# A change to a kernel

A Trainium2 kernel in Tile. Each change is traced through the code before it is run; then its result is given, and at the end why.

## The inputs

From the reference program:

~~~python
D_MODEL = 1024
BATCH = 1
SEQ = 512
DEPTH = 2
D_MIX = D_MODEL
N_MIXERS = 4
D_GROUP = D_MIX // N_MIXERS
HEAD_DIM = 64
N_HEADS = D_GROUP // HEAD_DIM
CONF_KERNEL = 31
SHORT_KERNEL = 3
POOL_WINDOWS = (2, 4, 8, 16)
POOL_GROUP = D_GROUP // len(POOL_WINDOWS)
CHUNK = 128
D_FF = 2816
N_IN_PIECES = 8
D_IN = N_IN_PIECES * D_GROUP
FFN_RESIDUAL = 0.5
EPS = 1e-6
kernel_name = "hybrid_macaron_parallel_conv_pool_gmlp"
_first_inputs = setup_inputs
_narrow_inputs = setup_inputs
~~~

The reference program's inputs, by name, type and shape:

~~~text
x: float32 [1, 512, 1024]
ffn1_norm: float32 [2, 1024]
ffn1_w1: float32 [2, 1024, 2816]
ffn1_w3: float32 [2, 1024, 2816]
ffn1_w2: float32 [2, 2816, 1024]
mix_norm: float32 [2, 1024]
w_in: float32 [2, 1024, 2048]
conf_conv_w: float32 [2, 31, 256]
conf_conv_b: float32 [2, 256]
conf_ln_g: float32 [2, 256]
conf_ln_b: float32 [2, 256]
sconv_w: float32 [2, 3, 256]
pool_w: float32 [2, 4, 64, 64]
pool_scale: float32 [2, 256]
gmlp_ln_g: float32 [2, 256]
gmlp_ln_b: float32 [2, 256]
gmlp_w_s: float32 [2, 4, 128, 128]
gmlp_b_s: float32 [2, 4, 128]
w_out: float32 [2, 1024, 1024]
ffn2_norm: float32 [2, 1024]
ffn2_w1: float32 [2, 1024, 2816]
ffn2_w3: float32 [2, 1024, 2816]
ffn2_w2: float32 [2, 2816, 1024]
final_norm: float32 [1024]
~~~

## The kernel

This version passes the check below.

~~~python
from contextlib import ExitStack
import numpy as np
import concourse.bass as bass
import concourse.tile as tile
from concourse import mybir
from concourse._compat import with_exitstack
from concourse.masks import make_identity
F32 = mybir.dt.float32
F32R = mybir.dt.float32r
AF = mybir.ActivationFunctionType
ALU = mybir.AluOpType
P = 128
T = 512
D = 1024
KD = D // P
DFF = 2816
KF = DFF // P
KH = KF // 2
DEPTH = 2
EPS = 1e-6
TAPS = 31
NB = T // P
WARM = 40
SUB = [(0, 2), (2, 2), (4, 2), (6, 2), (8, 2), (10, 1)]
MIX_ORDER = (4, 5, 2, 3, 6, 7)
C_CW = 0
C_CB = C_CW + 2 * TAPS
C_CG = C_CB + 2
C_CBB = C_CG + 2
C_SW = C_CBB + 2
C_PS = C_SW + 6
C_LAYER = C_PS + 2
C_IW = DEPTH * C_LAYER
C_R16 = C_IW + 2
C_ALL = C_R16 + 32
@with_exitstack
def trunk(ctx: ExitStack, tc: tile.TileContext, x, par, gains, tab, w13, w2, wi, wg, wo, out):
    nc = tc.nc
    V, S, G, PE = nc.vector, nc.scalar, nc.gpsimd, nc.tensor
    const = ctx.enter_context(tc.tile_pool(name="const", bufs=1))
    acts = ctx.enter_context(tc.tile_pool(name="acts", bufs=1))
    wts = ctx.enter_context(tc.tile_pool(name="wts", bufs=4))
    tmp = ctx.enter_context(tc.tile_pool(name="tmp", bufs=2))
    small = ctx.enter_context(tc.tile_pool(name="small", bufs=2))
    psm = ctx.enter_context(tc.tile_pool(name="psm", bufs=8, space=bass.MemoryType.PSUM))
    mean_w = const.tile([P, P], F32, name="mean_w")
    V.memset(mean_w, 1.0 / 256.0)
    ones = const.tile([P, 4], F32, name="ones")
    V.memset(ones, 1.0)
    expo = const.tile([P, 4], F32, name="expo")
    V.memset(expo, -0.5)
    warm = const.tile([P, 4], F32, name="warm")
    S.activation(warm, ones, AF.Silu)
    xt = [acts.tile([P, D], F32, name=f"x{b}", tag=f"x{b}") for b in range(NB)]
    def load_gain(i):
        g = tmp.tile([P, D], F32, tag="gain", name=f"gain{i}", bufs=1)
        nc.sync.dma_start(g, gains[i])
        return g
    for b in (2, 3):
        nc.sync.dma_start(xt[b], x[b])
    first_gain = load_gain(0)
    ident = const.tile([P, P], F32, name="ident")
    make_identity(nc, ident)
    def bank(name, shape=(P, T)):
        return psm.tile(list(shape), F32, tag="ps", name=name)
    def load(src, shape, name):
        raw = wts.tile(list(shape), F32, tag="raw", name=f"raw_{name}", bufs=4)
        nc.sync.dma_start(raw, src)
        return raw
    def split_w(raw, shape, name, pool=None, tags=("whi", "wlo")):
        pool = pool or wts
        hi = pool.tile(list(shape), F32R, tag=tags[0], name=f"whi_{name}")
        S.copy(hi, raw)
        lo = pool.tile(list(shape), F32R, tag=tags[1], name=f"wlo_{name}")
        V.tensor_tensor(lo, raw, hi.bitcast(F32), ALU.subtract)
        return hi, lo
    def load_w(src, ncol, name):
        return split_w(load(src, (P, ncol), name), (P, ncol), name)
    def mm3(ps, sh, sl, mh, ml, first, last, more=False):
        PE.matmul(ps, sh, mh, start=first, stop=False, skip_group_check=more)
        PE.matmul(ps, sh, ml, start=False, stop=False, skip_group_check=more)
        PE.matmul(ps, sl, mh, start=False, stop=last, skip_group_check=more)
    def rsqrt(v, n, name):
        y = small.tile([P, n], F32, tag=f"ry{n}", name=f"ry_{name}")
        G.tensor_tensor(y, v, expo[:, 0:n], ALU.pow)
        return y
    class Norm:
        def __init__(self, name, index):
            self.name, self.index = name, index
            self.ss, self.xn = {}, {}
            self.gain = None
            self.hi = self.lo = None
        def square(self, b, c):
            with tc.high_priority(offset=400):
                if b not in self.ss:
                    self.ss[b] = small.tile([P, 2], F32, tag="ss", name=f"ss_{self.name}{b}", bufs=4)
                sq = tmp.tile([P, T], F32, tag="sq", name=f"sq_{self.name}{b}{c}", bufs=1)
                S.activation(
                    sq, xt[b][:, c * T : (c + 1) * T], AF.Square, scale=1.0 / 32.0,
                    accum_out=self.ss[b][:, c : c + 1],
                )
        def scale(self, b):
            with tc.high_priority(offset=400):
                if self.gain is None:
                    self.gain = first_gain if self.index == 0 else load_gain(self.index)
                v = small.tile([P, 1], F32, tag="nv", name=f"nv_{self.name}{b}", bufs=4)
                ss = self.ss[b]
                V.tensor_scalar(v, ss[:, 0:1], ss[:, 1:2], EPS, ALU.add, ALU.add)
                y = rsqrt(v, 1, f"{self.name}{b}")
                xn = tmp.tile([P, D], F32, tag="xn", name=f"xn_{self.name}{b}")
                V.scalar_tensor_tensor(xn, xt[b], y, self.gain, ALU.mult, ALU.mult)
                self.xn[b] = xn
        def turn(self, b):
            with tc.high_priority(offset=400):
                if self.hi is None:
                    self.hi = [acts.tile([P, 4, T], F32R, tag=f"gh{q}", name=f"gh{q}_{self.name}") for q in range(2)]
                    self.lo = [acts.tile([P, 4, T], F32R, tag=f"gl{q}", name=f"gl{q}_{self.name}") for q in range(2)]
                s = slice(b * P, (b + 1) * P)
                for q in range(2):
                    ps = bank(f"pt_{self.name}{b}{q}", (P, 4, P))
                    for k in range(4):
                        c = (4 * q + k) * P
                        PE.transpose(ps[:, k], self.xn[b][:, c : c + P], ident)
                    S.copy(self.hi[q][:, :, s], ps)
                    V.tensor_tensor(self.lo[q][:, :, s], ps, self.hi[q][:, :, s].bitcast(F32), ALU.subtract)
        def h(self, k):
            return self.hi[k // 4][:, k % 4]
        def l(self, k):
            return self.lo[k // 4][:, k % 4]
        def last(self, b):
            self.scale(b)
            nc.sync.dma_start(out[b], self.xn[b])
    HALF = (slice(0, 256), slice(256, 512))
    def up(f, nrm, turns, name):
        a = [
            [acts.tile([P, n, T], F32, tag=f"a{h}{j}", name=f"a{h}{j}_{name}") for j, (_, n) in enumerate(SUB)]
            for h in range(2)
        ]
        s1, s2 = [], []
        def sums(j):
            n = SUB[j][1]
            a11, a21 = a[0][j][:, :, HALF[0]], a[0][j][:, :, HALF[1]]
            a22 = a[1][j][:, :, HALF[1]]
            t1 = acts.tile([P, n, 256], F32, tag=f"S{j}", name=f"s1_{name}{j}")
            V.tensor_tensor(t1, a21, a22, ALU.subtract)
            t2 = acts.tile([P, n, 256], F32, tag=f"U{j}", name=f"s2_{name}{j}")
            V.tensor_tensor(t2, t1, a11, ALU.subtract)
            V.tensor_tensor(a21, a11, a21, ALU.subtract)
            s1.append(t1)
            s2.append(t2)
        def out_of(p1, p3, h, j, i, k):
            sg = tmp.tile([P, T], F32, tag="sg", name=f"sg_{name}{k}", bufs=2)
            S.activation(sg, p1, AF.Silu)
            V.tensor_tensor(a[h][j][:, i], p3, sg, ALU.mult)
        order = [(h, j, i) for j, (_, n) in enumerate(SUB) for h in range(2) for i in range(n)]
        heads = []
        for h, j, i in order[:2]:
            k = h * KH + SUB[j][0] + i
            ps = [bank(f"p{e}_{name}{k}") for e in (1, 3)]
            w = [load_w(w13[f, k, e], D, f"{name}{'ab'[e]}{k}") for e in range(2)]
            heads.append((h, j, i, k, ps, w))
        for r in (1, 0):
            for _, _, _, _, ps, w in heads:
                for e in range(2):
                    for k in range(KD):
                        c = slice(k * P, (k + 1) * P)
                        mm3(
                            ps[e][:, HALF[r]], w[e][0][:, c], w[e][1][:, c],
                            nrm.h(k)[:, HALF[r]], nrm.l(k)[:, HALF[r]], k == 0, k == KD - 1,
                        )
            if r == 1:
                turns()
        for h, j, i, k, ps, _ in heads:
            out_of(ps[0], ps[1], h, j, i, k)
        for h, j, i in order[2:]:
            kf = h * KH + SUB[j][0] + i
            ps = []
            for e in range(2):
                w = load_w(w13[f, kf, e], D, f"{name}{'ab'[e]}{kf}")
                p = bank(f"p{2 * e + 1}_{name}{kf}")
                for k in range(KD):
                    c = slice(k * P, (k + 1) * P)
                    mm3(p, w[0][:, c], w[1][:, c], nrm.h(k), nrm.l(k), k == 0, k == KD - 1)
                ps.append(p)
            out_of(ps[0], ps[1], h, j, i, kf)
            if h == 1 and i == SUB[j][1] - 1:
                sums(j)
        return a, s1, s2
    def down(f, a, s1, s2, nxt, name, end=False):
        tt = [acts.tile([P, 4, T], F32, tag=("gh0", "gh1", "gl0")[q], name=f"tt{q}_{name}") for q in range(3)]
        def tview(j):
            n = SUB[j][1]
            return tt[j // 2][:, (j % 2) * 2 : (j % 2) * 2 + n]
        def piece(r, c, j, m):
            k, n = SUB[j]
            return load(w2[f, r, c, :, k : k + n], (P, n, T), f"{name}{m}{j}")
        def wsplit(raw, j, m):
            return split_w(raw, (P, SUB[j][1], T), f"{name}{m}{j}")
        def asplit(src, j, m):
            n = SUB[j][1]
            hi = acts.tile([P, n, 256], F32R, tag="ah", name=f"ah_{name}{m}{j}", bufs=6)
            S.copy(hi, src)
            lo = acts.tile([P, n, 256], F32R, tag="al", name=f"al_{name}{m}{j}", bufs=6)
            V.tensor_tensor(lo, src, hi.bitcast(F32), ALU.subtract)
            return hi, lo
        def product(banks, j, av, wv, more=False, tiles=(0, 1)):
            n = SUB[j][1]
            for t in tiles:
                ts = slice(t * P, (t + 1) * P)
                for i in range(n):
                    mm3(
                        banks[t], av[0][:, i, ts], av[1][:, i, ts], wv[0][:, i], wv[1][:, i],
                        not more and j == 0 and i == 0, j == len(SUB) - 1 and i == n - 1, more,
                    )
        def add(r, c, t, ps, sign):
            b = 2 * r + t
            xs = xt[b][:, c * T : (c + 1) * T]
            with tc.high_priority(offset=400):
                V.scalar_tensor_tensor(xs, ps, 0.5 * sign, xs, ALU.mult, ALU.add)
        def quarter(r, h, j):
            return a[h][j][:, :, HALF[r]]
        J = range(len(SUB))
        Z = [bank(f"pz{t}_{name}") for t in range(2)]
        X = [bank(f"px{t}_{name}") for t in range(2)]
        for j in J:
            b11 = piece(0, 0, j, "a")
            av, wv = asplit(quarter(0, 0, j), j, "a"), wsplit(b11, j, "a")
            product(X, j, av, wv)
            b12 = piece(0, 1, j, "b")
            V.tensor_tensor(tview(j), b11, b12, ALU.add)
            av, wv = asplit(s1[j], j, "b"), wsplit(tview(j), j, "b")
            product(Z, j, av, wv)
        for t in range(2):
            add(0, 0, t, X[t], 1)
            add(1, 1, t, Z[t], 1)
        Q = [bank(f"pq{t}_{name}") for t in range(2)]
        for j in J:
            b12, b22 = piece(0, 1, j, "c"), piece(1, 1, j, "d")
            V.tensor_tensor(b12, b12, b22, ALU.add)
            av, wv = asplit(quarter(1, 0, j), j, "c"), wsplit(b12, j, "c")
            product(Q, j, av, wv)
            V.tensor_tensor(tview(j), tview(j), b22, ALU.add)
            av, wv = asplit(s2[j], j, "d"), wsplit(tview(j), j, "d")
            product(X, j, av, wv, True)
        for t in range(2):
            add(1, 1, t, Q[t], -1)
            add(0, 1, t, X[t], -1)
            add(1, 0, t, X[t], 1)
            add(1, 1, t, X[t], -1)
            nxt.square(2 + t, 1)
        W = [bank(f"pw{t}_{name}") for t in range(2)]
        for j in J:
            b21 = piece(1, 0, j, "e")
            av, wv = asplit(quarter(0, 1, j), j, "e"), wsplit(b21, j, "e")
            V.tensor_tensor(s2[j], s2[j], quarter(0, 1, j), ALU.add)
            product(W, j, av, wv)
            V.tensor_tensor(tview(j), tview(j), b21, ALU.add)
            av, wv = asplit(quarter(1, 1, j), j, "f"), wsplit(tview(j), j, "f")
            product(Q, j, av, wv, True)
        for t in range(2):
            add(1, 0, t, Q[t], 1)
            nxt.square(2 + t, 0)
            if end:
                nxt.last(2 + t)
            else:
                nxt.scale(2 + t)
        for t in range(2):
            add(0, 0, t, W[t], 1)
            nxt.square(t, 0)
        held = []
        for j in J:
            b22 = piece(1, 1, j, "g")
            av, wv = asplit(s2[j], j, "g"), wsplit(b22, j, "g")
            if j < 4:
                product(Z, j, av, wv, True)
            else:
                held.append((j, av, wv))
            if j == 3 and not end:
                for t in range(2):
                    nxt.turn(2 + t)
        for t in range(2):
            for j, av, wv in held:
                product(Z, j, av, wv, True, (t,))
            add(0, 1, t, Z[t], 1)
            nxt.square(t, 1)
            if end:
                nxt.last(t)
            else:
                nxt.scale(t)
    def ffn(f, nrm, nxt, name, turns, end=False):
        down(f, *up(f, nrm, turns, name), nxt, name, end)
    class Scratch:
        def __init__(self, nm):
            self.nm = nm
            self.f32 = [f"S{j}" for j in range(5)] + [f"U{j}" for j in range(5)] + ["ah"] * 6 + ["al"] * 6
            self.pairs = {F32: ["a13", "a14"], F32R: [f"a0{j}" for j in range(5)] + [f"a1{j}" for j in range(3)]}
            self.half = {F32: None, F32R: None}
        def __call__(self, name, dt=F32, shape=(P, T)):
            if dt == F32 and self.f32:
                tag = self.f32.pop(0)
                return acts.tile(list(shape), F32, tag=tag, name=name, bufs=6 if tag in ("ah", "al") else 1)
            if self.half[dt] is None:
                pair = acts.tile([P, 2, T], dt, tag=self.pairs[dt].pop(0), name=f"pair_{name}")
                self.half[dt] = pair[:, 1]
                flat = pair[:, 0]
            else:
                flat = self.half[dt]
                self.half[dt] = None
            if len(shape) == 3:
                flat = flat.rearrange("p (a b) -> p a b", a=shape[1])
            return flat
    def mixers(l, nrm, nxt, turns):
        base = l * C_LAYER
        nm = f"L{l}"
        scratch = Scratch(nm)
        def col(c):
            return pt[:, c : c + 1]
        tg, tw, tp = (scratch(f"tab{i}_{nm}") for i in range(3))
        ws = scratch(f"ws_{nm}", shape=(P, 4, P))
        for i, t in enumerate((tg, tw, tp)):
            nc.sync.dma_start(t, tab[l, i])
        G.affine_select(
            ws, tw.rearrange("p (h t) -> p h t", t=P),
            pattern=[[0, 4], [1, P]], compare_op=ALU.is_ge, fill=0.0, base=0, channel_multiplier=-1,
        )
        def proj_w(mt):
            return load_w(wi[l, mt], D, f"{nm}i{mt}")
        def proj_mm(p, w, c=slice(0, T)):
            for k in range(KD):
                ks = slice(k * P, (k + 1) * P)
                mm3(p[:, c], w[0][:, ks], w[1][:, ks], nrm.h(k)[:, c], nrm.l(k)[:, c], k == 0, k == KD - 1)
        def proj(mt):
            w = proj_w(mt)
            p = bank(f"pi_{nm}{mt}")
            proj_mm(p, w)
            return p
        wgt = load_w(wg[l, :, 0:D], D, f"{nm}g0"), load_w(wg[l, :, D : 2 * D], D, f"{nm}g1")
        vn = [None, None]
        def values(bp):
            pv = bank(f"pgv_{nm}{bp}", (P, 2, 256))
            for bb in range(2):
                b = 2 * bp + bb
                bs = slice(b * P, (b + 1) * P)
                for k in range(KD):
                    w = wgt[k // 4]
                    c = slice((k % 4) * 256, (k % 4 + 1) * 256)
                    mm3(pv[:, bb, :], nrm.h(k)[:, bs], nrm.l(k)[:, bs], w[0][:, c], w[1][:, c], k == 0, k == KD - 1)
            vt = scratch(f"gv_{nm}{bp}", shape=(P, 2, 256))
            st = small.tile([P, 2, 6], F32, tag="bst", name=f"bst_{nm}{bp}")
            mv = small.tile([P, 2, 2], F32, tag="bmv", name=f"bmv_{nm}{bp}")
            var = small.tile([P, 2], F32, tag="bva", name=f"bva_{nm}{bp}")
            for bb in range(2):
                V.bn_stats(st[:, bb], pv[:, bb])
                V.bn_aggr(mv[:, bb], st[:, bb])
            V.tensor_scalar_add(var, mv[:, :, 1], EPS)
            rs = rsqrt(var, 2, f"gl_{nm}{bp}")
            V.scalar_tensor_tensor(var, mv[:, :, 0], -1.0, rs, ALU.mult, ALU.mult)
            for bb in range(2):
                S.activation(
                    vt[:, bb], pv[:, bb], AF.Identity, bias=var[:, bb : bb + 1], scale=rs[:, bb : bb + 1]
                )
            V.tensor_tensor(vt, vt, tg[:, None, 0:256].broadcast_to([P, 2, 256]), ALU.mult)
            V.tensor_tensor(vt, vt, tg[:, None, 256:512].broadcast_to([P, 2, 256]), ALU.add)
            vn[bp] = vt
        ya = []
        def gated(j, pg, pv):
            g = scratch(f"cg_{nm}{j}")
            S.activation(g, pg, AF.Sigmoid)
            v = scratch(f"cv_{nm}{j}")
            V.tensor_tensor(v, pv, g, ALU.mult)
            ya.append((v, g))
        values(1)
        wgate, wval = proj_w(2), proj_w(0)
        pg, pv = bank(f"pi_{nm}2"), bank(f"pi_{nm}0")
        proj_mm(pg, wgate, HALF[1])
        proj_mm(pv, wval, HALF[1])
        turns()
        proj_mm(pg, wgate, HALF[0])
        proj_mm(pv, wval, HALF[0])
        gated(0, pg, pv)
        pg = proj(3)
        gated(1, pg, proj(1))
        values(0)
        mix = {}
        def pool(j):
            pp = proj(10 + j)
            xp = scratch(f"px_{nm}{j}")
            S.copy(xp, pp)
            bufs = [scratch(f"pw_{nm}{j}{i}") for i in range(2)]
            cur = xp
            for i, w in enumerate((1, 2) if j == 0 else (1, 2, 4, 8)):
                nx = bufs[i % 2]
                if i < (1 if j == 0 else 3):
                    S.copy(nx[:, 0:w], cur[:, 0:w])
                    V.tensor_tensor(nx[:, w:], cur[:, w:], cur[:, : T - w], ALU.add)
                else:
                    S.copy(nx[0:64], cur[0:64])
                    S.copy(nx[64:P, 0:w], cur[64:P, 0:w])
                    V.tensor_tensor(nx[64:P, w:], cur[64:P, w:], cur[64:P, : T - w], ALU.add)
                cur = nx
            d = bufs[0]
            n = slice(0, 16)
            V.tensor_tensor(d[:, n], cur[:, n], pt[:, C_R16 + 16 * j : C_R16 + 16 * j + 16], ALU.mult)
            V.tensor_tensor(d[:, n], d[:, n], xp[:, n], ALU.subtract)
            V.scalar_tensor_tensor(d[:, 16:], cur[:, 16:], col(C_IW + j), xp[:, 16:], ALU.mult, ALU.subtract)
            return d
        def pooled(j, d):
            py = bank(f"py_{nm}{j}")
            PE.matmul(py, tp[:, 256 + j * P : 256 + (j + 1) * P], d, start=True, stop=True)
            hi = scratch(f"yc_{nm}{j}h", F32R)
            S.activation(hi, py, AF.Copy, scale=col(base + C_PS + j))
            lo = scratch(f"yc_{nm}{j}l", F32R)
            V.scalar_tensor_tensor(lo, py, col(base + C_PS + j), hi.bitcast(F32), ALU.mult, ALU.subtract)
            mix[4 + j] = hi, lo
        def split2(t, name):
            hi = scratch(f"{name}h", F32R)
            S.copy(hi, t)
            lo = scratch(f"{name}l", F32R)
            V.tensor_tensor(lo, t, hi.bitcast(F32), ALU.subtract)
            return hi, lo
        def sconv(j, between):
            pc = proj(6 + j)
            c = scratch(f"sc_{nm}{j}")
            S.copy(c, pc)
            px = proj(8 + j)
            between()
            V.tensor_tensor(c, px, c, ALU.mult)
            acc = scratch(f"sa_{nm}{j}")
            for kk in range(3):
                cw = col(base + C_SW + j * 3 + 2 - kk)
                if kk == 0:
                    S.activation(acc, c, AF.Copy, scale=cw)
                else:
                    V.scalar_tensor_tensor(
                        acc[:, kk:], c[:, : T - kk], cw, acc[:, kk:], ALU.mult, ALU.add
                    )
            pb = proj(4 + j)
            V.tensor_tensor(acc, pb, acc, ALU.mult)
            mix[2 + j] = split2(acc, f"yb_{nm}{j}")
        def gating(j):
            pu = proj(12 + j)
            u = scratch(f"gu_{nm}{j}")
            S.copy(u, pu)
            pm = bank(f"pm_{nm}{j}")
            for b in range(NB):
                for hh in range(2):
                    h = 2 * j + hh
                    PE.matmul(
                        pm[hh * 64 : (hh + 1) * 64, b * P : (b + 1) * P],
                        vn[b // 2][:, b % 2, h * 64 : (h + 1) * 64],
                        ws[:, h, :],
                        start=True, stop=True,
                    )
            y = scratch(f"yd_{nm}{j}")
            V.tensor_tensor(
                y.rearrange("p (n t) -> p n t", t=P), pm.rearrange("p (n t) -> p n t", t=P),
                tp[:, None, j * P : (j + 1) * P].broadcast_to([P, NB, P]), ALU.add,
            )
            V.tensor_tensor(y, y, u, ALU.mult)
            mix[6 + j] = split2(y, f"yd_{nm}{j}")
        ds = [pool(j) for j in range(2)]
        for j in range(2):
            sconv(j, lambda: pooled(j, ds[j]))
        for j in range(2):
            gating(j)
        wr, pw = {}, {}
        def fetch(c):
            for i in range(3):
                src = wo[l, c, :, 2 * i : 2 * i + 2]
                raw = load(src, (P, 2, T), f"{nm}o{c}{i}")
                wr[c, i] = split_w(raw, (P, 2, T), f"{nm}o{c}{i}")
        def part(b, c):
            pw[b, c] = bank(f"po_{nm}{b}{c}")
            bs = slice(b * P, (b + 1) * P)
            for i in range(3):
                for e in range(2):
                    hi, lo = mix[MIX_ORDER[2 * i + e]]
                    mm3(
                        pw[b, c], hi[:, bs], lo[:, bs], wr[c, i][0][:, e], wr[c, i][1][:, e],
                        i == 0 and e == 0, False,
                    )
        fetch(0)
        for kk in range(TAPS):
            for j in range(2):
                v, acc = ya[j]
                cw = col(base + C_CW + j * TAPS + TAPS - 1 - kk)
                if kk == 0:
                    S.activation(acc, v, AF.Identity, bias=col(base + C_CB + j), scale=cw)
                else:
                    V.scalar_tensor_tensor(acc[:, kk:], v[:, : T - kk], cw, acc[:, kk:], ALU.mult, ALU.add)
        part(2, 0)
        part(3, 0)
        pmn = bank(f"pmn_{nm}")
        for j in range(2):
            PE.matmul(pmn, mean_w, ya[j][1], start=(j == 0), stop=(j == 1))
        part(0, 0)
        part(1, 0)
        for j in range(2):
            V.tensor_tensor(ya[j][1], ya[j][1], pmn, ALU.subtract)
            S.activation(ya[j][0], ya[j][1], AF.Square)
        pst = bank(f"pst_{nm}")
        for b in range(NB):
            for j in range(2):
                PE.matmul(
                    pst[:, b : b + 1], ya[j][0][:, b * P : (b + 1) * P], ones[:, 0:1],
                    start=(j == 0), stop=(j == 1),
                )
        fetch(1)
        part(2, 1)
        v4 = small.tile([P, NB], F32, tag="rv4", name=f"rv_{nm}")
        V.tensor_scalar(v4, pst[:, 0:NB], 1.0 / 256.0, EPS, ALU.mult, ALU.add)
        rc = rsqrt(v4, NB, f"cl_{nm}")
        pr = bank(f"pr_{nm}")
        for b in range(NB):
            PE.transpose(pr[:, b * P : (b + 1) * P], rc[:, b : b + 1].broadcast_to([P, P]), ident)
        part(3, 1)
        for j in range(2):
            y, sg = ya[j][1], ya[j][0]
            g, b = col(base + C_CG + j), col(base + C_CBB + j)
            V.tensor_tensor(y, y, pr, ALU.mult)
            S.activation(sg, y, AF.Sigmoid, bias=b, scale=g)
            V.tensor_scalar(y, y, g, b, ALU.mult, ALU.add)
            V.tensor_tensor(y, y, sg, ALU.mult)
            mix[j] = split2(y, f"ya_{nm}{j}")
        wa = []
        for c in range(2):
            raw = load(wo[l, c, :, 6:8], (P, 2, T), f"{nm}oa{c}")
            wa.append(split_w(raw, (P, 2, T), f"{nm}oa{c}", acts, (f"gh{c}", f"gl{c}")))
        part(0, 1)
        part(1, 1)
        for b in (2, 3, 0, 1):
            bs = slice(b * P, (b + 1) * P)
            for c in range(2):
                for e in range(2):
                    hi, lo = mix[e]
                    mm3(pw[b, c], hi[:, bs], lo[:, bs], wa[c][0][:, e], wa[c][1][:, e], False, e == 1)
                with tc.high_priority(offset=400):
                    xs = xt[b][:, c * T : (c + 1) * T]
                    V.tensor_tensor(xs, pw[b, c], xs, ALU.add)
                nxt.square(b, c)
            nxt.scale(b)
        for b in (2, 3):
            nxt.turn(b)
    ctx.enter_context(tc.manual_schedule(engines={mybir.EngineType.PE}))
    pd = bank("pd")
    for i in range(WARM):
        PE.matmul(pd[:, 0:P], mean_w, mean_w, start=True, stop=True)
    nrm = Norm("n0", 0)
    for b in (2, 3):
        for c in range(2):
            nrm.square(b, c)
        nrm.scale(b)
    for b in (0, 1):
        nc.sync.dma_start(xt[b], x[b])
    for b in (0, 1):
        for c in range(2):
            nrm.square(b, c)
        nrm.scale(b)
    pt = const.tile([P, C_ALL], F32, name="pt")
    nc.sync.dma_start(pt, par)
    for b in (2, 3):
        nrm.turn(b)
    for l in range(DEPTH):
        def turns(nrm=nrm):
            for b in (0, 1):
                nrm.turn(b)
        nx = Norm(f"m{l}", 3 * l + 1)
        ffn(2 * l, nrm, nx, f"f{l}a", turns)
        nrm = nx
        def turns(nrm=nrm):
            for b in (0, 1):
                nrm.turn(b)
        nx = Norm(f"b{l}", 3 * l + 2)
        mixers(l, nrm, nx, turns)
        nrm = nx
        def turns(nrm=nrm):
            for b in (0, 1):
                nrm.turn(b)
        nx = Norm(f"a{l + 1}", 3 * l + 3)
        ffn(2 * l + 1, nrm, nx, f"f{l}b", turns, end=l + 1 == DEPTH)
        nrm = nx
def _lay_out(a):
    f = {k: np.asarray(v) for k, v in a.items()}
    L = DEPTH
    def cols(v):
        return v.reshape(-1, P).T
    par = np.zeros((P, C_ALL), np.float32)
    tab = np.zeros((L, 3, P, T), np.float32)
    for l in range(L):
        b = l * C_LAYER
        par[:, b + C_CW : b + C_CW + 2 * TAPS] = (
            f["conf_conv_w"][l].reshape(TAPS, 2, P).transpose(2, 1, 0).reshape(P, -1)
        )
        par[:, b + C_CB : b + C_CB + 2] = cols(f["conf_conv_b"][l])
        par[:, b + C_CG : b + C_CG + 2] = cols(f["conf_ln_g"][l])
        par[:, b + C_CBB : b + C_CBB + 2] = cols(f["conf_ln_b"][l])
        par[:, b + C_SW : b + C_SW + 6] = (
            f["sconv_w"][l].reshape(3, 2, P).transpose(2, 1, 0).reshape(P, -1)
        )
        par[:, b + C_PS : b + C_PS + 2] = cols(f["pool_scale"][l])
        tab[l, 0, :, 0:256] = f["gmlp_ln_g"][l][None]
        tab[l, 0, :, 256:512] = f["gmlp_ln_b"][l][None]
        tab[l, 2, :, 0:256] = (
            np.repeat(f["gmlp_b_s"][l], 64, axis=0).reshape(2, P, P).transpose(1, 0, 2).reshape(P, -1)
        )
        tab[l, 1] = f["gmlp_w_s"][l].transpose(2, 0, 1).reshape(P, -1)
        pw = tab[l, 2, :, 256:512].reshape(P, 2, P)
        for g in range(4):
            r = slice((g % 2) * 64, (g % 2) * 64 + 64)
            pw[r, g // 2, r] = f["pool_w"][l, g]
    for j, (wa, wb) in enumerate(((2, 4), (8, 16))):
        for r, w in ((slice(0, 64), wa), (slice(64, P), wb)):
            par[r, C_IW + j] = 1.0 / w
            par[r, C_R16 + 16 * j : C_R16 + 16 * j + 16] = 1.0 / np.minimum(np.arange(1, 17), w)
    def up(w):
        return w.reshape(KD, P, KF, P).transpose(2, 1, 0, 3).reshape(KF, P, D)
    def tiles(w, m):
        k = w.shape[0] // P
        return w.reshape(k, P, m, P).transpose(2, 1, 0, 3).reshape(m, P, k * P)
    norms, w13, w2 = [], [], []
    for l in range(L):
        norms += [f["ffn1_norm"][l], f["mix_norm"][l], f["ffn2_norm"][l]]
        for n in ("ffn1", "ffn2"):
            w13.append(np.stack([up(f[f"{n}_w1"][l]), up(f[f"{n}_w3"][l])], axis=1))
            w2.append(f[f"{n}_w2"][l].reshape(2, KH, P, 2, T).transpose(0, 3, 2, 1, 4))
    norms.append(f["final_norm"])
    gains = np.stack([np.broadcast_to(v, (P, D)) for v in norms])
    wi = np.stack([tiles(f["w_in"][l][:, : 14 * P], 14) for l in range(L)])
    wg = np.stack(
        [f["w_in"][l][:, 14 * P :].reshape(KD, P, 256).transpose(1, 0, 2).reshape(P, -1) for l in range(L)]
    )
    wt = np.stack([f["w_out"][l].reshape(KD, P, 2, T).transpose(2, 1, 0, 3) for l in range(L)])
    wo = wt[:, :, :, list(MIX_ORDER) + [0, 1]]
    c = np.ascontiguousarray
    return {
        "x": c(f["x"].reshape(NB, P, D)), "par": par, "gains": c(gains), "tab": tab,
        "w13": c(np.stack(w13)), "w2": c(np.stack(w2)), "wi": c(wi), "wg": c(wg), "wo": c(wo),
    }
def kernel(**inputs):
    import concourse.bacc as bacc
    from concourse.bass_utils import run_bass_kernel_spmd
    arrays = _lay_out(inputs)
    nc = bacc.Bacc("TRN2", target_bir_lowering=False, num_devices=1)
    args = [
        nc.dram_tensor(n, a.shape, mybir.dt.from_np(a.dtype), kind="ExternalInput").ap()
        for n, a in arrays.items()
    ]
    args.append(nc.dram_tensor("out", (NB, P, D), F32, kind="ExternalOutput").ap())
    with tile.TileContext(nc) as tc:
        trunk(tc, *args)
    r = run_bass_kernel_spmd(nc, [arrays], core_ids=[0])
    return np.ascontiguousarray(r.results[0]["out"].reshape(1, T, D))
~~~

## The check

Each version is built for the chip and then run in the instruction-level simulator with its race detector on. The run must end, and the outputs must be finite and agree with the reference within bounds. A version can fail by a data race, a semaphore race, a deadlock, NaN or inf, wrong values, a read of memory that it has not written, or a refusal by the build. The simulator fills memory that was never written with NaN and refuses most reads of bytes that still belong to an earlier tile. Tile gives a tile its slot at its first write; tiles of one tag take their slots in the order in which the code first writes them, while other ready work may be reordered; a deadlock over slots is found when the kernel is built.

## Change 1, to the kernel above

~~~diff
--- before.py
+++ after.py
@@ -39,7 +39,7 @@
     V, S, G, PE = nc.vector, nc.scalar, nc.gpsimd, nc.tensor
     const = ctx.enter_context(tc.tile_pool(name="const", bufs=1))
     acts = ctx.enter_context(tc.tile_pool(name="acts", bufs=1))
-    wts = ctx.enter_context(tc.tile_pool(name="wts", bufs=4))
+    wts = ctx.enter_context(tc.tile_pool(name="wts", bufs=3))
     tmp = ctx.enter_context(tc.tile_pool(name="tmp", bufs=2))
     small = ctx.enter_context(tc.tile_pool(name="small", bufs=2))
     psm = ctx.enter_context(tc.tile_pool(name="psm", bufs=8, space=bass.MemoryType.PSUM))
@@ -64,7 +64,7 @@
     def bank(name, shape=(P, T)):
         return psm.tile(list(shape), F32, tag="ps", name=name)
     def load(src, shape, name):
-        raw = wts.tile(list(shape), F32, tag="raw", name=f"raw_{name}", bufs=4)
+        raw = wts.tile(list(shape), F32, tag="raw", name=f"raw_{name}", bufs=5)
         nc.sync.dma_start(raw, src)
         return raw
     def split_w(raw, shape, name, pool=None, tags=("whi", "wlo")):
@@ -87,9 +87,11 @@
     class Norm:
         def __init__(self, name, index):
             self.name, self.index = name, index
+            self.quarters = index % 3 != 1
             self.ss, self.xn = {}, {}
             self.gain = None
-            self.hi = self.lo = None
+            self.op = {}
+            self.t = {}
         def square(self, b, c):
             with tc.high_priority(offset=400):
                 if b not in self.ss:
@@ -110,23 +112,75 @@
                 xn = tmp.tile([P, D], F32, tag="xn", name=f"xn_{self.name}{b}")
                 V.scalar_tensor_tensor(xn, xt[b], y, self.gain, ALU.mult, ALU.mult)
                 self.xn[b] = xn
+        def turned(self, b, q):
+            ps = bank(f"pt_{self.name}{b}{q}", (P, 4, P))
+            for k in range(4):
+                c = (4 * q + k) * P
+                PE.transpose(ps[:, k], self.xn[b][:, c : c + P], ident)
+            return ps
+        def operand(self, key, tag):
+            t = acts.tile([P, 2, 4, 256], F32R, tag=tag, name=f"{key}_{self.name}")
+            self.op[key] = t[:, 0], t[:, 1]
+            return self.op[key]
+        def sum_tile(self, key, j):
+            self.t[key] = acts.tile([P, 4, 256], F32, tag=f"SU{j}", name=f"{key}f_{self.name}")
+            return self.t[key]
         def turn(self, b):
+            if not self.quarters:
+                with tc.high_priority(offset=400):
+                    if "h0" not in self.op:
+                        for q in range(2):
+                            for e, p in enumerate("hl"):
+                                self.op[f"{p}{q}"] = acts.tile(
+                                    [P, 4, T], F32R, tag=f"q{2 * q + e}", name=f"g{p}{q}_{self.name}"
+                                )
+                    s = slice(b * P, (b + 1) * P)
+                    for q in range(2):
+                        ps = self.turned(b, q)
+                        hi, lo = self.op[f"h{q}"], self.op[f"l{q}"]
+                        S.copy(hi[:, :, s], ps)
+                        V.tensor_tensor(lo[:, :, s], ps, hi[:, :, s].bitcast(F32), ALU.subtract)
+                return
+            r = b // 2
+            s = slice(b % 2 * P, (b % 2 + 1) * P)
+            n = f"B{{}}{r + 1}"
+            if n.format(1) not in self.op:
+                if r == 1:
+                    self.operand("B12", "q6")
+                    self.operand("B22", "q5")
+                    self.sum_tile("B12", 0)
+                    self.sum_tile("B22", 1)
+                else:
+                    self.operand("B11", "q0")
+                    self.operand("B21", "q1")
+                    self.sum_tile("T4", 3)
+            ps = []
             with tc.high_priority(offset=400):
-                if self.hi is None:
-                    self.hi = [acts.tile([P, 4, T], F32R, tag=f"gh{q}", name=f"gh{q}_{self.name}") for q in range(2)]
-                    self.lo = [acts.tile([P, 4, T], F32R, tag=f"gl{q}", name=f"gl{q}_{self.name}") for q in range(2)]
-                s = slice(b * P, (b + 1) * P)
                 for q in range(2):
-                    ps = bank(f"pt_{self.name}{b}{q}", (P, 4, P))
-                    for k in range(4):
-                        c = (4 * q + k) * P
-                        PE.transpose(ps[:, k], self.xn[b][:, c : c + P], ident)
-                    S.copy(self.hi[q][:, :, s], ps)
-                    V.tensor_tensor(self.lo[q][:, :, s], ps, self.hi[q][:, :, s].bitcast(F32), ALU.subtract)
+                    ps.append(self.turned(b, q))
+                    hi, lo = self.op[n.format(q + 1)]
+                    S.copy(hi[:, :, s], ps[q])
+                    V.tensor_tensor(lo[:, :, s], ps[q], hi[:, :, s].bitcast(F32), ALU.subtract)
+            t = self.t
+            if r == 1:
+                S.copy(t["B12"][:, :, s], ps[0])
+                S.copy(t["B22"][:, :, s], ps[1])
+            else:
+                t1, t2, t4 = t["B12"][:, :, s], t["B22"][:, :, s], t["T4"][:, :, s]
+                V.tensor_tensor(t1, ps[0], t1, ALU.subtract)
+                V.scalar_tensor_tensor(t2, t1, -1.0, t2, ALU.mult, ALU.subtract)
+                V.scalar_tensor_tensor(t4, t2, -1.0, ps[1], ALU.mult, ALU.subtract)
+        def third(self):
+            V.tensor_tensor(self.sum_tile("T3", 2), self.t["B22"], self.t["B12"], ALU.subtract)
+            self.split("T3", "T3", "q4")
+        def split(self, key, of, tag):
+            hi, lo = self.operand(key, tag)
+            S.copy(hi, self.t[of])
+            V.tensor_tensor(lo, self.t[of], hi.bitcast(F32), ALU.subtract)
         def h(self, k):
-            return self.hi[k // 4][:, k % 4]
+            return self.op[f"h{k // 4}"][:, k % 4]
         def l(self, k):
-            return self.lo[k // 4][:, k % 4]
+            return self.op[f"l{k // 4}"][:, k % 4]
         def last(self, b):
             self.scale(b)
             nc.sync.dma_start(out[b], self.xn[b])
@@ -136,71 +190,133 @@
             [acts.tile([P, n, T], F32, tag=f"a{h}{j}", name=f"a{h}{j}_{name}") for j, (_, n) in enumerate(SUB)]
             for h in range(2)
         ]
-        s1, s2 = [], []
+        s1, s2 = {}, {}
         def sums(j):
             n = SUB[j][1]
             a11, a21 = a[0][j][:, :, HALF[0]], a[0][j][:, :, HALF[1]]
             a22 = a[1][j][:, :, HALF[1]]
-            t1 = acts.tile([P, n, 256], F32, tag=f"S{j}", name=f"s1_{name}{j}")
-            V.tensor_tensor(t1, a21, a22, ALU.subtract)
-            t2 = acts.tile([P, n, 256], F32, tag=f"U{j}", name=f"s2_{name}{j}")
-            V.tensor_tensor(t2, t1, a11, ALU.subtract)
+            t = acts.tile([P, 2, n, 256], F32, tag=f"SU{j}", name=f"s_{name}{j}")
+            s1[j], s2[j] = t[:, 0], t[:, 1]
+            V.tensor_tensor(s1[j], a21, a22, ALU.subtract)
+            V.tensor_tensor(s2[j], s1[j], a11, ALU.subtract)
             V.tensor_tensor(a21, a11, a21, ALU.subtract)
-            s1.append(t1)
-            s2.append(t2)
-        def out_of(p1, p3, h, j, i, k):
-            sg = tmp.tile([P, T], F32, tag="sg", name=f"sg_{name}{k}", bufs=2)
-            S.activation(sg, p1, AF.Silu)
-            V.tensor_tensor(a[h][j][:, i], p3, sg, ALU.mult)
-        order = [(h, j, i) for j, (_, n) in enumerate(SUB) for h in range(2) for i in range(n)]
-        heads = []
-        for h, j, i in order[:2]:
-            k = h * KH + SUB[j][0] + i
-            ps = [bank(f"p{e}_{name}{k}") for e in (1, 3)]
-            w = [load_w(w13[f, k, e], D, f"{name}{'ab'[e]}{k}") for e in range(2)]
-            heads.append((h, j, i, k, ps, w))
+        W = (P, 2, 4, P)
+        def quarters(i):
+            return {
+                (m, k): load(w13[f, i, m, k], W, f"{name}{i}{m}{k}") for m in range(2) for k in range(2)
+            }
+        i = KH - 1
+        raw = quarters(i)
+        w = {}
+        for n, (m, k) in enumerate(((0, 0), (0, 1), (1, 0), (1, 1))):
+            hi = wts.tile(list(W), F32R, tag="whi" if n < 3 else "sum", name=f"whi_{name}{i}{m}{k}", bufs=3 if n < 3 else 1)
+            S.copy(hi, raw[m, k])
+            lo = wts.tile(list(W), F32R, tag="wlo" if n < 3 else "raw", name=f"wlo_{name}{i}{m}{k}", bufs=3 if n < 3 else 5)
+            V.tensor_tensor(lo, raw[m, k], hi.bitcast(F32), ALU.subtract)
+            w[m, k] = hi, lo
+        ps = {(m, e): bank(f"p{2 * e + 1}_{name}{i}{m}") for m in range(2) for e in range(2)}
         for r in (1, 0):
-            for _, _, _, _, ps, w in heads:
+            for m in range(2):
                 for e in range(2):
                     for k in range(KD):
-                        c = slice(k * P, (k + 1) * P)
+                        hi, lo = w[m, k // 4]
+                        g = nrm.op[f"B{k // 4 + 1}{r + 1}"]
                         mm3(
-                            ps[e][:, HALF[r]], w[e][0][:, c], w[e][1][:, c],
-                            nrm.h(k)[:, HALF[r]], nrm.l(k)[:, HALF[r]], k == 0, k == KD - 1,
+                            ps[m, e][:, HALF[r]], hi[:, e, k % 4], lo[:, e, k % 4],
+                            g[0][:, k % 4], g[1][:, k % 4], k == 0, k == KD - 1,
                         )
             if r == 1:
+                nrm.third()
                 turns()
-        for h, j, i, k, ps, _ in heads:
-            out_of(ps[0], ps[1], h, j, i, k)
-        for h, j, i in order[2:]:
-            kf = h * KH + SUB[j][0] + i
-            ps = []
+        for m in range(2):
+            sg = tmp.tile([P, T], F32, tag="sg", name=f"sg_{name}{i}{m}", bufs=1)
+            S.activation(sg, ps[m, 0], AF.Silu)
+            V.tensor_tensor(a[m][-1][:, 0], ps[m, 1], sg, ALU.mult)
+        sums(len(SUB) - 1)
+        nrm.split("T2", "B22", "q3")
+        nrm.split("T1", "B12", "q2")
+        nrm.split("T4", "T4", "q6")
+        def product(p, wv, key, first, last):
+            hi, lo = wv
+            g = nrm.op[key]
             for e in range(2):
-                w = load_w(w13[f, kf, e], D, f"{name}{'ab'[e]}{kf}")
-                p = bank(f"p{2 * e + 1}_{name}{kf}")
-                for k in range(KD):
-                    c = slice(k * P, (k + 1) * P)
-                    mm3(p, w[0][:, c], w[1][:, c], nrm.h(k), nrm.l(k), k == 0, k == KD - 1)
-                ps.append(p)
-            out_of(ps[0], ps[1], h, j, i, kf)
-            if h == 1 and i == SUB[j][1] - 1:
+                for k in range(4):
+                    mm3(
+                        p[:, e], hi[:, e, k], lo[:, e, k], g[0][:, k], g[1][:, k],
+                        first and e == 0 and k == 0, last and k == 3, not first,
+                    )
+        def gate(sg, p1, p3, to, sign):
+            S.activation(sg, p1, AF.Silu, scale=sign)
+            if sign > 0:
+                V.tensor_tensor(to, p3, sg, ALU.mult)
+            else:
+                V.scalar_tensor_tensor(to, p3, sign, sg, ALU.mult, ALU.mult)
+        for i in range(KH - 1):
+            j, jj = i // 2, i % 2
+            to = {(m, r): a[m][j][:, jj, HALF[r]] for m in range(2) for r in range(2)}
+            raw = quarters(i)
+            a11, a12, a21, a22 = (raw[m, k] for m in range(2) for k in range(2))
+            nm = f"{name}{i}"
+            def sw(t, m):
+                return split_w(t, W, f"{nm}{m}")
+            X, Wb, Z = (bank(f"p{x}_{nm}", (P, 2, 256)) for x in "xwz")
+            sn = tmp.tile([P, 2, 2, 256], F32, tag="xn", name=f"sn_{nm}")
+            s5 = tmp.tile([P, 2, 256], F32, tag="sq", name=f"s5_{nm}", bufs=1)
+            product(X, sw(a11, "a"), "B11", True, True)
+            S.copy(sn[:, 0], X)
+            p1 = wts.tile(list(W), F32, tag="sum", name=f"sum_{nm}", bufs=1)
+            V.tensor_tensor(p1, a21, a22, ALU.add)
+            product(Wb, sw(a12, "b"), "B21", True, True)
+            V.tensor_tensor(a21, a11, a21, ALU.add)
+            V.tensor_tensor(a11, p1, a11, ALU.add)
+            product(X, sw(a11, "c"), "T2", False, True)
+            V.tensor_tensor(a12, a11, a12, ALU.add)
+            S.copy(sn[:, 1], X)
+            V.tensor_tensor(sn[:, 0], Wb, sn[:, 0], ALU.add)
+            gate(sn[:, 0, 0], sn[:, 0, 0], sn[:, 0, 1], to[0, 0], 1.0)
+            product(Z, sw(p1, "d"), "T1", True, True)
+            S.copy(s5, Z)
+            product(X, sw(a21, "e"), "T3", False, True)
+            V.tensor_tensor(s5, X, s5, ALU.add)
+            gate(s5[:, 0], s5[:, 0], s5[:, 1], to[1, 1], -1.0)
+            product(Z, sw(a12, "f"), "B22", False, True)
+            V.tensor_tensor(sn[:, 1], Z, sn[:, 1], ALU.add)
+            gate(sn[:, 1, 0], sn[:, 1, 0], sn[:, 1, 1], to[0, 1], 1.0)
+            product(X, sw(a22, "g"), "T4", False, True)
+            sg = tmp.tile([P, 256], F32, tag="sg", name=f"sg_{nm}", bufs=1)
+            gate(sg, X[:, 0], X[:, 1], to[1, 0], -1.0)
+            if jj == 1:
                 sums(j)
         return a, s1, s2
     def down(f, a, s1, s2, nxt, name, end=False):
-        tt = [acts.tile([P, 4, T], F32, tag=("gh0", "gh1", "gl0")[q], name=f"tt{q}_{name}") for q in range(3)]
+        tt = [acts.tile([P, 4, T], F32, tag=("q0", "q1", "q3")[q], name=f"tt{q}_{name}") for q in range(3)]
         def tview(j):
             n = SUB[j][1]
             return tt[j // 2][:, (j % 2) * 2 : (j % 2) * 2 + n]
+        def add_on(j, r, c):
+            k, n = SUB[j]
+            G.dma_start(tview(j), w2[f, r, c, :, k : k + n], accum_op=ALU.add)
         def piece(r, c, j, m):
             k, n = SUB[j]
             return load(w2[f, r, c, :, k : k + n], (P, n, T), f"{name}{m}{j}")
         def wsplit(raw, j, m):
             return split_w(raw, (P, SUB[j][1], T), f"{name}{m}{j}")
+        pairs = []
         def asplit(src, j, m):
             n = SUB[j][1]
-            hi = acts.tile([P, n, 256], F32R, tag="ah", name=f"ah_{name}{m}{j}", bufs=6)
+            if len(pairs) % 2 == 0:
+                t = acts.tile(
+                    [P, 2, 2, 2 * 256], F32R, tag=("q2", "q4", "q5", "q6")[len(pairs) // 2 % 4],
+                    name=f"as_{name}{m}{j}",
+                )
+                pairs.extend([t[:, 0], t[:, 1]])
+                t = pairs[-2]
+                pairs.append(None)
+            else:
+                pairs.pop()
+                t = pairs[-1]
+            hi, lo = (t[:, e, : n * 256].rearrange("p (n t) -> p n t", n=n) for e in range(2))
             S.copy(hi, src)
-            lo = acts.tile([P, n, 256], F32R, tag="al", name=f"al_{name}{m}{j}", bufs=6)
             V.tensor_tensor(lo, src, hi.bitcast(F32), ALU.subtract)
             return hi, lo
         def product(banks, j, av, wv, more=False, tiles=(0, 1)):
@@ -239,7 +355,7 @@
             V.tensor_tensor(b12, b12, b22, ALU.add)
             av, wv = asplit(quarter(1, 0, j), j, "c"), wsplit(b12, j, "c")
             product(Q, j, av, wv)
-            V.tensor_tensor(tview(j), tview(j), b22, ALU.add)
+            add_on(j, 1, 1)
             av, wv = asplit(s2[j], j, "d"), wsplit(tview(j), j, "d")
             product(X, j, av, wv, True)
         for t in range(2):
@@ -254,7 +370,7 @@
             av, wv = asplit(quarter(0, 1, j), j, "e"), wsplit(b21, j, "e")
             V.tensor_tensor(s2[j], s2[j], quarter(0, 1, j), ALU.add)
             product(W, j, av, wv)
-            V.tensor_tensor(tview(j), tview(j), b21, ALU.add)
+            add_on(j, 1, 0)
             av, wv = asplit(quarter(1, 1, j), j, "f"), wsplit(tview(j), j, "f")
             product(Q, j, av, wv, True)
         for t in range(2):
@@ -292,20 +408,19 @@
     class Scratch:
         def __init__(self, nm):
             self.nm = nm
-            self.f32 = [f"S{j}" for j in range(5)] + [f"U{j}" for j in range(5)] + ["ah"] * 6 + ["al"] * 6
-            self.pairs = {F32: ["a13", "a14"], F32R: [f"a0{j}" for j in range(5)] + [f"a1{j}" for j in range(3)]}
-            self.half = {F32: None, F32R: None}
+            self.free = {
+                F32: [(f"SU{j}", 2) for j in range(5)] + [("SU5", 1), ("a05", 1), ("a15", 1)]
+                + [(f"a{h}{j}", 2) for j in range(4) for h in range(2)],
+                F32R: [("q4", 4), ("q5", 4), ("q6", 4), ("a04", 2), ("a14", 2)],
+            }
+            self.left = {F32: [], F32R: []}
         def __call__(self, name, dt=F32, shape=(P, T)):
-            if dt == F32 and self.f32:
-                tag = self.f32.pop(0)
-                return acts.tile(list(shape), F32, tag=tag, name=name, bufs=6 if tag in ("ah", "al") else 1)
-            if self.half[dt] is None:
-                pair = acts.tile([P, 2, T], dt, tag=self.pairs[dt].pop(0), name=f"pair_{name}")
-                self.half[dt] = pair[:, 1]
-                flat = pair[:, 0]
-            else:
-                flat = self.half[dt]
-                self.half[dt] = None
+            left = self.left[dt]
+            if not left:
+                tag, n = self.free[dt].pop(0)
+                t = acts.tile([P, n, T], dt, tag=tag, name=f"scr_{name}")
+                left.extend(t[:, i] for i in range(n))
+            flat = left.pop(0)
             if len(shape) == 3:
                 flat = flat.rearrange("p (a b) -> p a b", a=shape[1])
             return flat
@@ -525,7 +640,7 @@
         wa = []
         for c in range(2):
             raw = load(wo[l, c, :, 6:8], (P, 2, T), f"{nm}oa{c}")
-            wa.append(split_w(raw, (P, 2, T), f"{nm}oa{c}", acts, (f"gh{c}", f"gl{c}")))
+            wa.append(split_w(raw, (P, 2, T), f"{nm}oa{c}", acts, (f"q{2 * c}", f"q{2 * c + 1}")))
         part(0, 1)
         part(1, 1)
         for b in (2, 3, 0, 1):
@@ -613,7 +728,7 @@
             par[r, C_IW + j] = 1.0 / w
             par[r, C_R16 + 16 * j : C_R16 + 16 * j + 16] = 1.0 / np.minimum(np.arange(1, 17), w)
     def up(w):
-        return w.reshape(KD, P, KF, P).transpose(2, 1, 0, 3).reshape(KF, P, D)
+        return w.reshape(2, 4, P, 2, KH, P).transpose(4, 3, 0, 2, 1, 5)
     def tiles(w, m):
         k = w.shape[0] // P
         return w.reshape(k, P, m, P).transpose(2, 1, 0, 3).reshape(m, P, k * P)
@@ -621,7 +736,7 @@
     for l in range(L):
         norms += [f["ffn1_norm"][l], f["mix_norm"][l], f["ffn2_norm"][l]]
         for n in ("ffn1", "ffn2"):
-            w13.append(np.stack([up(f[f"{n}_w1"][l]), up(f[f"{n}_w3"][l])], axis=1))
+            w13.append(np.stack([up(f[f"{n}_w1"][l]), up(f[f"{n}_w3"][l])], axis=4))
             w2.append(f[f"{n}_w2"][l].reshape(2, KH, P, 2, T).transpose(0, 3, 2, 1, 4))
     norms.append(f["final_norm"])
     gains = np.stack([np.broadcast_to(v, (P, D)) for v in norms])
~~~

### Trace

Step 1. The hunks, in order.
- `wts` default bufs goes 4 to 3 (tags `whi`, `wlo`); `raw` goes 4 to 5.
- `Norm` gets `quarters = index % 3 != 1`, dicts `op` and `t`, and `turned`, `operand`, `sum_tile`, `third`, `split`. Tags `gh*`/`gl*` give way to `q0`..`q6` (8 KiB each), and tags `S*`/`U*` to `SU0`..`SU5`.
- `up` becomes a seven-product scheme on [P,2,4,P] weight quarters, with new tag `sum`; `xn` and `sq` are borrowed and `sg` falls to one buffer.
- `down`: `tt` moves to `q0`, `q1`, `q3`; `add_on` is an accumulating DMA from GpSimd; `asplit` replaces tags `ah`/`al` (6 buffers each) by pairs rotating over `q2`, `q4`, `q5`, `q6`.
- `Scratch` draws from `SU*`, `a**`, `q4`..`q6`; `wa` uses `q0`..`q3`.
- The host layout of `w13` changes to match.

Step 2. Layout. `up(w)` reshapes to (k, k4, p, m, i, col) and transposes by (4,3,0,2,1,5) to (i, m, k, p, k4, col). Stacking on axis 4 gives (i, m, k, p, e, k4, col), and `np.stack(w13)` puts f in front. `w13[f, i, m, k]` is then (P, 2, 4, P), which equals `W`. The shapes agree.

Step 3. Space, in bytes per partition. acts: x 16384, a 22×2048 = 45056, SU 5×4096+2048 = 22528, q 7×8192 = 57344, together 141312. wts: raw 20480, whi 12288, wlo 12288, sum 4096, together 49152. tmp: gain 4096, xn 8192, sq 2048, sg 2048, together 16384. const is about 1888 with padding and small about 768. The total is about 209504. The Trainium skill's SBUF page gives about 208 KiB usable, 212992, so it fits by roughly 3.4 KiB.

Step 4. The head of `up`, i = 10. Four `raw` tiles fill four of the five slots. The `hi` of n = 0..2 go to `whi`, and the fourth goes to `sum`. The fourth `lo` takes the fifth `raw` slot. Does anything wait on itself here? Its inputs are already loaded and its readers are the head's own matmuls, so all free afterwards. Four p banks plus the two `turned` banks of each block fit in eight.

Step 5. Accumulation bits. In the head, r = 1 starts on `HALF[1]` and r = 0 later starts on `HALF[0]` of the same bank. The PSUM page says `first_mm` clears bits and leaves data; the r = 1 half is complete by then, so it keeps its sums. In the loop `product`, only `e == 0 and k == 0` starts, so e = 1 finds clear bits and overwrites. Both hold.

Step 6. Slots for quarter norms. `q6` holds `B12`, then `T4`; `B12` is read only by the head's r = 1 pass, before `nrm.split("T4", "T4", "q6")`. `SU0`, `SU1` and `SU3` are read by `third`, by the r = 0 turn and by the splits, all before `sums(0)`, `sums(1)` and `sums(3)`. These release in time.

Step 7. `add_on`. `G.dma_start(tview(j), ..., accum_op=ALU.add)` is F32 to F32 into SBUF and is issued from GpSimd, the engine that the DMA page requires for accumulation. That page also warns about another access to the same bytes during an accumulate. Here the tile was written by `V.tensor_tensor(tview(j), b11, b12, ALU.add)` and is tracked, so the DMA waits for earlier accesses and the following `wsplit` waits for the DMA.

Step 8. The rotation in `asplit`. On the first call `len(pairs)` is 0, so the tag index is 0, `q2`; two entries and `None` make the length 3. The second call pops to 2 and uses the second half. The third call has length 2, index 1, `q4`. In general tile n has tag index n % 4 and serves calls 2n and 2n+1. Calls per FFN are 12 in the a/b loop, 12 in c/d, 12 in e/f and 6 in g: 42 calls, 21 tiles.
- First trips: tile 0 `q2`, tile 1 `q4`, tile 2 `q5`.
- Middle: calls 32 and 33 (e/f, j = 4) use tile 16, `q2`.
- Last loop: g j = 0,1 use tile 18, `q5`; j = 2,3 use tile 19, `q6`; j = 4,5 use tile 20, and 20 % 4 = 0, so `q2`.

Step 9. Does another tile take `q2` between tiles 16 and 20? In the g loop, `if j == 3 and not end:` calls `nxt.turn(2 + t)`. For `ffn(2 * l, ...)`, `nxt` is `Norm(f"m{l}", 3 * l + 1)`, index 1 for l = 0, and 1 % 3 != 1 is False. The branch `if not self.quarters` therefore runs and allocates with `tag=f"q{2 * q + e}"`: h0 `q0`, l0 `q1`, h1 `q2`, l1 `q3`. Within `turn(2)`, `S.copy(hi[:, :, s], ps)` with q = 1 writes h1 first. That stands in the code after the asplit of j = 3 and before the asplit of j = 4. The order on `q2` is tile 16, h1, tile 20, and `acts` has one buffer.

Step 10. Can h1 be released before tile 20 is needed? The matmul readers of h1 are `nrm.h(k)` for k = 4..7 in `mixers`: `values(1)`, `proj_mm`, `proj(...)`, `values(0)`, up to `gating`. Its remaining writes are in `turns()`, the turns of blocks 0 and 1. Those transpose `self.xn[0]`, written by `nxt.scale(0)`. That reads sums of squares from `nxt.square(0, 1)`, which reads `xt[0]` after `add(0, 1, t, Z[t], 1)`. `Z[0]` closes only with `for j, av, wv in held: product(Z, j, av, wv, True, (t,))`, whose `av` for j = 4 and 5 lie in tile 20.

The ring is therefore: tile 20 waits for the release of h1; h1 waits for `turns()` and the projections; these wait for `scale(0)`; that waits for `Z[0]`; and that waits for tile 20.

Step 11. Could reordering break the ring? First writes of one tag keep code order, so tile 20 cannot pass h1. High priority on `turn` only moves h1 earlier. Every link other than the slot is a data dependence. The fixed PE order also puts the held products before the mixer's matmuls, which agrees with the data flow.

Step 12. Remaining places. With a quarter norm as `nxt`, the call after the mixers, `for b in (2, 3): nxt.turn(b)`, follows all reads of `mix`, so `q5` and `q6` are free by then. `wa` on `q0`..`q3` comes after the last `nrm.h` read. The last FFN has `end=True` and skips the turn. Only the FFN that feeds a mixer closes the ring, and the first FFN (l = 0) already does so.

Step 13. Weighing. Shapes, space, accumulation flags and the accumulating DMA hold. The `q2` ring is certain on every schedule and is met at slot allocation, when the kernel is built, before any value is computed. The forecast is a deadlock over tag `q2` in the first `down`, between the mixer norm's h1 and the last `asplit` pair.

Verdict before the run: it deadlocks (chance of passing: 3 in 100).

### Result

The version deadlocked.

~~~text
DeadlockException: Deadlock detected!
Tile gain2_4837 (needed by I-4838, InstDMACopy from kernel.py::57) is waiting for a slot of tag 'gain' of pool 'tmp' (bufs=1); all of that tag's slots are held by gain1_3576.
Tile as_f0ag4_3717 (needed by I-3718, InstTensorCopy from kernel.py::319) is waiting for a slot of tag 'q2' of pool 'acts' (bufs=1); all of that tag's slots are held by gh1_m0_3685.
Tile whi_L0g1_3782 (needed by I-3783, InstTensorCopy from kernel.py::73) is waiting for a slot of tag 'whi' of pool 'wts' (bufs=3); all of that tag's slots are held by whi_L0g0_3776, whi_f0ag4_3720, whi_f0ag5_3728.
Tile raw_L0i10_4121 (needed by I-4122, InstDMACopy from kernel.py::68) is waiting for a slot of tag 'raw' of pool 'wts' (bufs=5); all of that tag's slots are held by raw_L0g1_3780, raw_L0i0_3857, raw_L0i1_4023, raw_L0i2_3851, raw_L0i3_3992.
If the tiles on a line above must be live at the same time, raise bufs= for their tag or give some of them another tag.
  line 764, in kernel: with tile.TileContext(nc) as tc:
~~~

## Trying a fix

Steps 9 and 10 found it: `as_f0ag4` waits for `q2`, held by `gh1_m0`. Pair 20 needs a tag that neither kind of norm takes in the turn ahead of it: `q4`. The same slip stands in `mixers`: `g0`, `g1`, `wgate` and `wval` are live together, but `whi` has 3 buffers, so `wval` must follow `wgate`.

~~~diff
--- before.py
+++ after.py
@@ -307,5 +307,5 @@
             if len(pairs) % 2 == 0:
                 t = acts.tile(
-                    [P, 2, 2, 2 * 256], F32R, tag=("q2", "q4", "q5", "q6")[len(pairs) // 2 % 4],
+                    [P, 2, 2, 2 * 256], F32R, tag=("q4", "q5", "q6", "q2")[len(pairs) // 2 % 4],
                     name=f"as_{name}{m}{j}",
                 )
@@ -486,12 +486,10 @@
             ya.append((v, g))
         values(1)
-        wgate, wval = proj_w(2), proj_w(0)
-        pg, pv = bank(f"pi_{nm}2"), bank(f"pi_{nm}0")
+        wgate = proj_w(2)
+        pg = bank(f"pi_{nm}2")
         proj_mm(pg, wgate, HALF[1])
-        proj_mm(pv, wval, HALF[1])
         turns()
         proj_mm(pg, wgate, HALF[0])
-        proj_mm(pv, wval, HALF[0])
-        gated(0, pg, pv)
+        gated(0, pg, proj(0))
         pg = proj(3)
         gated(1, pg, proj(1))
~~~

Pair 20 lands on `q4`, whose earlier pair 16 is finished; pair 19 on `q2` is multiplied before the turn. A quarter norm takes only `q6` and `q5` there. In `mixers` at most three weight pairs stay live. No byte is added. What remains is anything behind the deadlock: group checks on the second half of a bank in `product`, the accumulating DMA, or the seven-product numerics. Chance of passing: 77 in 100.

The patched version stopped with an error in the simulator.

~~~text
RuntimeError: I-543: start=False matmul into px_f0a0_522 outside an open accumulation group in that PSUM bank (none started, already stopped, or the data belongs to another group): missing start=True?
~~~

### A second try, on top of the first

The build now gets past slot allocation, so both slot faults are gone, and a fault they hid shows. `px_f0a0` is bank X of loop pass i = 0 in `up`. In its first call, `product(X, sw(a11, "a"), "B11", True, True)`, `start` is set only at e = 0, k = 0, but `last and k == 3` stops the group at the end of e = 0. The first matmul of e = 1 then has `start=False` and `skip_group_check=False` in a bank whose group is already stopped. Step 5 weighed the bits only. A second start would clear the bits of e = 0, and the later products into X and Z would overwrite it. A repair can keep one group open over both halves, with the stop at e = 1, k = 3. `Wb` and `Z` pass through the same line.

~~~diff
--- before.py
+++ after.py
@@ -244,5 +244,5 @@
                     mm3(
                         p[:, e], hi[:, e, k], lo[:, e, k], g[0][:, k], g[1][:, k],
-                        first and e == 0 and k == 0, last and k == 3, not first,
+                        first and e == 0 and k == 0, last and e == 1 and k == 3, not first,
                     )
         def gate(sg, p1, p3, to, sign):
~~~

The bank's group opens at e = 0, k = 0 and closes at e = 1, k = 3, so every `start=False` matmul of a first product finds it open, and each copy of X, `Wb` or Z follows the close. The bits stay as the later products need them. A simulator that kept stops per address would still hold e = 0 open at the read; the accumulating DMA and the numerics are also untried. Chance of passing: 77 in 100.

The patched version passed the check.

The passing run confirms the new tag order and a `product` whose group closes at e = 1, k = 3; it was not run on a chip. The tag order cures the ring. The moved stop only puts the group right for the check: by the Trainium skill's PSUM page, `last_mm` acts as no flag. No run tested the `wgate` hunk alone, and it gives up `wval`'s `HALF[1]` matmuls ahead of `turns()`.

## Why change 1 failed

The rule, from the stated check: first writes of one tag keep code order, so a scratch tile placed after a long-lived operand on a single slot waits for all of that operand's remaining writes and reads, and if any of these depends on the scratch tile, nothing can proceed. The starting kernel gave `asplit` the tags `ah` and `al`, which no norm operand used.

The second fault is one of group bookkeeping. The simulator wants a checked `start=False` matmul to find the bank's group open. The starting `up` gave each of its groups its own start and stop. The new `product` ran one group over two halves and stopped after the first. The bits were right: the start at e = 0 cleared them for the whole bank.

A further ring stood in `mixers`, shown by no run alone. With three `whi` slots, `wval` waits for `wgate`, whose `HALF[0]` matmuls stand behind `wval`'s `HALF[1]` matmuls in the manual PE order; both `wgt` tiles stay live until `values(0)`. Four `wts` buffers had protected it.

The trace in hindsight. The forecast of a deadlock was right. Steps 8 to 10 decided it, and the message names that tile and holder. The recount gives 42 calls, 21 tiles, 20 % 4 = 0, and 209504 bytes against about 208 KiB.

Step 5 was right about the bits but did not look at the stop: `last and k == 3` closed the group after e = 0, and the simulator refused the next matmul. Step 13 was therefore wrong, for this check, to say that the accumulation flags hold. Step 12 did not follow `wts` from 4 to 3. In `mixers`, two `wgt` tiles, `wgate` and `wval` need four `whi` slots before `values(0)`.

The deadlock left the bits, the accumulating DMA and the seven-product numerics untried. The patched version passed with all three in it, so the check found no fault in them.

To carry over. When a change lets rotating scratch tiles share single-slot tags with a longer-lived operand, find every scratch tile that is first written on the operand's tag after the operand, and check whether the operand's release depends on that tile's use. When a pool loses a buffer, also count the tiles of each tag live at once in every later phase. When one accumulation group covers several regions of a bank, check where it stops as well as where it starts.
